# A change to a kernel

A Trainium2 kernel in Tile. Each change is traced through the code before it is run; then its result is given, and at the end why.

## The inputs

From the reference program:

~~~python
D_MODEL = 1024
BATCH = 1
SEQ = 512
DEPTH = 1
DEC_BATCH = 8
DEC_SEQ = 4
PAST_LEN = 256
PAGE_SIZE = 128
A_GROUPS = ((128, 1), (512, 4), (2048, 16))
A_HEADS_PER_GROUP = 4
A_HEADS = 12
A_HEAD_DIM = 128
A_WIDTH = A_HEADS * A_HEAD_DIM
A_OUT = A_HEADS_PER_GROUP * A_HEAD_DIM
A_BLOCK = 128
G_HEADS = 8
G_DK = 128
G_DV = 128
G_QK = G_HEADS * G_DK
G_V = G_HEADS * G_DV
G_CONV_CH = 2 * G_QK + G_V
G_CONV = 4
G_CHUNK = 64
N_BRANCH = 2
D_FF = 2816
NORM_EPS = 1e-6
IN_SIZES = (A_WIDTH, A_WIDTH, A_WIDTH, G_CONV_CH, G_V, G_HEADS, G_HEADS, N_BRANCH * D_MODEL)
IN_WIDTH = 3 * A_WIDTH + G_CONV_CH + G_V + 2 * G_HEADS + N_BRANCH * D_MODEL
kernel_name = 'hybrid_dilated_attn_gated_deltanet_step'
_drawn_inputs = setup_inputs
def setup_inputs(seed: int = 0) -> dict:
    key = jax.random.key(seed)
    ks = jax.random.split(key, 24)
    f32 = jnp.float32
    nrm = lambda k, shape, scale: jax.random.normal(k, shape, f32) * scale
    gain = lambda k, shape: 1.0 + 0.02 * jax.random.normal(k, shape, f32)
    wins = [min(w, PAST_LEN) for (w, _) in A_GROUPS]
    kv_shape = lambda wb: (DEPTH, DEC_BATCH, wb, 2, A_HEADS_PER_GROUP, A_HEAD_DIM)
    dt = jnp.exp(jax.random.uniform(ks[14], (DEPTH, G_HEADS), f32, math.log(1e-3), math.log(0.1)))
    return {
        'x_prompt': nrm(ks[0], (BATCH, SEQ, D_MODEL), 1.0),
        'x_sample': nrm(ks[1], (DEC_BATCH, DEC_SEQ, D_MODEL), 1.0),
        'cache_kv_w128': nrm(ks[2], kv_shape(wins[0]), 1.0),
        'cache_kv_w512': nrm(ks[3], kv_shape(wins[1]), 1.0),
        'cache_kv_w2048': nrm(ks[4], kv_shape(wins[2]), 1.0),
        'state_conv': nrm(ks[5], (DEPTH, DEC_BATCH, G_CONV - 1, G_CONV_CH), 1.0),
        'state_ssm': nrm(ks[6], (DEPTH, DEC_BATCH, G_HEADS, G_DK, G_DV), 0.1),
        'norm_ffn1': gain(ks[7], (DEPTH, D_MODEL)),
        'w_ffn1_gu': nrm(ks[8], (DEPTH, D_MODEL, 2 * D_FF), D_MODEL ** -0.5),
        'w_ffn1_down': nrm(ks[9], (DEPTH, D_FF, D_MODEL), D_FF ** -0.5),
        'norm_mix': gain(ks[10], (DEPTH, D_MODEL)),
        'w_in': nrm(ks[11], (DEPTH, D_MODEL, IN_WIDTH), D_MODEL ** -0.5),
        'conv_w': nrm(ks[12], (DEPTH, G_CONV, G_CONV_CH), G_CONV ** -0.5),
        'gdn_a_log': jnp.log(jax.random.uniform(ks[13], (DEPTH, G_HEADS), f32, 1.0, 16.0)),
        'gdn_dt_bias': dt + jnp.log(-jnp.expm1(-dt)),
        'gdn_norm': gain(ks[15], (DEPTH, G_DV)),
        'w_proj_a': nrm(ks[16], (DEPTH, A_OUT, D_MODEL), A_OUT ** -0.5),
        'w_proj_b': nrm(ks[17], (DEPTH, G_V, D_MODEL), G_V ** -0.5),
        'w_out': nrm(ks[18], (DEPTH, D_MODEL, D_MODEL), D_MODEL ** -0.5),
        'norm_ffn2': gain(ks[19], (DEPTH, D_MODEL)),
        'w_ffn2_gu': nrm(ks[20], (DEPTH, D_MODEL, 2 * D_FF), D_MODEL ** -0.5),
        'w_ffn2_down': nrm(ks[21], (DEPTH, D_FF, D_MODEL), D_FF ** -0.5),
        'norm_out': gain(ks[22], (D_MODEL,)),
    }
def setup_inputs(seed=0):
    import zlib
    import numpy as np
    out = dict(_drawn_inputs(seed))
    spreads = {}
    factors = {'norm_ffn1': 4.404,
     'gdn_norm': 47.125,
     'norm_ffn2': 7.503,
     'norm_out': 7.927,
     'cache_kv_w128': 6.884,
     'cache_kv_w512': 3.975,
     'cache_kv_w2048': 3.232}
    for name, (base, spread) in spreads.items():
        noise = np.random.default_rng([zlib.crc32(name.encode()), seed]).standard_normal(out[name].shape)
        drawn = base * np.exp(spread * noise) if base else spread * noise
        out[name] = __import__('jax').numpy.asarray(drawn.astype(out[name].dtype))
    for name, factor in factors.items():
        out[name] = (out[name] * factor).astype(out[name].dtype)
    return out
~~~

## The kernel

This version passes the check below. Parts that the changes do not touch are left out, as marked.

~~~python
import math
from contextlib import ExitStack
import ml_dtypes
import numpy as np
import concourse.bass as bass
import concourse.tile as tile
from concourse import mybir
F32 = mybir.dt.float32
F32R = mybir.dt.float32r
I32 = mybir.dt.int32
AF = mybir.ActivationFunctionType
ALU = mybir.AluOpType
AX = mybir.AxisListType
P = 128
DM = 1024
KT = 8
NPR = 512
NSA = 32
NT = 544
NH = 272
FT = 22
FB = 11
EPS = 1e-6
NEG = -1.0e30
SCALE = 128.0 ** -0.5
SLOPES = [2.0 ** (-8.0 * (i + 1) / 12.0) for i in range(12)]
DIL = (1, 4, 16)
GRP = 4
CHUNK = 8
RING = 4096
C_KA, C_VA, C_QKV, C_Z, C_B, C_A, C_GATE = 1536, 3072, 4608, 7680, 8704, 8712, 8720
CFG = dict(S=62, S2=4, G=4, G2=8, RAW=2, U3=3, H=10, HM=4, LA=4, LAG=3.0, SLACK=0.0, BANKS=3, PRE=4, LOV=("pa", "pb"), CV=0, WARM=6, W2=2, DUE=2, RES=0, RQ="gpsimd")
MIX_ORDER = [("p", 0), ("a", 0), ("p", 1), ("a", 1), ("p", 2), ("p", 3), ("a", 2), ("a", 3)]
MIX_ORDER += [("z", n) for n in range(6)] + [("t", 0), ("t", 1)] + [("z", n) for n in (6, 7)]
class Meter:
    def __init__(self, nc):
        self.t = dict.fromkeys(("vector", "scalar", "gpsimd", "tensor", "sync", "dma"), 0.0)
        self.ready, self.used = {}, {}
        self.step_end = 0.0
        for n in ("vector", "scalar", "gpsimd", "tensor", "sync"):
            setattr(self, n, Metered(self, getattr(nc, n), n))
    def note(self, eng, op, args, kw):
        outs = [kw[k] for k in ("out", "accum_out") if isinstance(kw.get(k), bass.AP)]
        ins = [v for k, v in kw.items() if k not in ("out", "accum_out") and isinstance(v, bass.AP)]
        pos = [a for a in args if isinstance(a, bass.AP)]
        if "out" in kw:
            ins += pos
        else:
            outs, ins = pos[:1] + outs, ins + pos[1:]
        n = max(math.prod(a.shape[1:]) for a in (outs + ins if eng == "vector" else outs))
        psum = any(a.space == bass.MemoryType.PSUM for a in ins)
        name = lambda a: a.tensor.name
        z = (0.0, eng)
        hold = [self.used.get(name(a), z) for a in outs]
        if op == "dma_start":
            hold = [d for d in hold if d[1] != eng]
        dep = max(d + self.lag(e, eng) for d, e in [self.ready.get(name(a), z) for a in ins] + hold)
        t0 = max(self.t[eng], dep)
        if op == "dma_start":
            self.t[eng] = t0 + (0.53 if eng == "sync" else 1.0)
# ... lines 61 to 83 left out
    def lag(src, dst):
        if src == dst:
            return {"vector": 0.13, "gpsimd": 0.06}.get(src, 0.0)
        if src == "tensor":
            return 0.2
        return 0.25 if dst == "tensor" else 0.14
    def when(self, a):
        return self.ready[a.tensor.name][0] + 0.25
class Metered:
    def __init__(self, meter, eng, name):
        self.meter, self.eng, self.name = meter, eng, name
    def __getattr__(self, op):
        f = getattr(self.eng, op)
        def call(*args, **kw):
            r = f(*args, **kw)
            self.meter.note(self.name, op, args, kw)
            return r
        return call
class Plan:
    def __init__(self):
        self.tiles = []
        self.ids = {}
    def tid(self, mat, k, c0):
        key = (mat, k, c0)
        if key not in self.ids:
            self.ids[key] = len(self.tiles)
            self.tiles.append(key)
        return self.ids[key]
    def col(self, mat, ks, c0):
        return [self.tid(mat, k, c0) for k in ks]
def stagger(n, tail, head=0):
    out = [(i, h) for h in range(2) for i in range(head)]
    for i in range(head, n - tail):
        out += [(i, 0), (i, 1)]
    out += [(i, h) for h in range(2) for i in range(n - tail, n)]
    return out
def make_plan():
    pl = Plan()
    units = []
    def ffn(which):
        gu, dn = f"w_ffn{which}_gu", f"w_ffn{which}_down"
        for b in range(2):
            order = stagger(FB, 0, 2 if b == 0 else 0) if (which, b) != (1, 0) else stagger(FB, 2, 2)
            for f, h in order:
                f += b * FB
                units.append(("g", which, f, h, pl.col(gu, range(KT), f * P)))
                units.append(("u", which, f, h, pl.col(gu, range(KT), (FT + f) * P)))
            for n, h in stagger(KT, 0 if b == 0 else 2 if which == 1 else 4):
                units.append(("d", which, b, n, h, pl.col(dn, range(b * FB, b * FB + FB), n * P)))
    def gates(n):
        for ab in range(2):
            for h in range(2):
                units.append(("gate", n, ab, h, pl.col("w_in", range(KT), C_GATE + ab * 1024 + n * P)))
# ... lines 137 to 155 left out
    for n0 in range(0, 8, 2):
        for n in (n0, n0 + 1):
            if ("t", n) not in MIX_ORDER:
                gates(n)
        for n, h in stagger(2, 2 if n0 == 6 else 0):
            units.append(("pa", n0 + n, h, pl.col("w_proj_a", range(4), (n0 + n) * P)))
            units.append(("pb", n0 + n, h, pl.col("w_proj_b", range(8), (n0 + n) * P)))
    for n, h in stagger(8, 2, 2):
        units.append(("wo", n, h, pl.col("w_out", range(8), n * P)))
    ffn(2)
    return pl, units
def consts():
    i = np.arange(P)
    ident = np.eye(P, dtype=np.float32)
    tri = (i[:, None] <= i[None, :]).astype(np.float32)
    negm = np.where(i[:, None] <= i[None, :], 0.0, NEG).astype(np.float32)
    blk4 = i // 4
    same = blk4[:, None] == blk4[None, :]
    tri_s = (same & (i[:, None] <= i[None, :])).astype(np.float32)
    neg_s = np.where(same & (i[:, None] <= i[None, :]), 0.0, NEG).astype(np.float32)
    ones_s = same.astype(np.float32)
    hb = (blk4[:, None] == np.arange(32)[None, :]).astype(np.float32)
    mb = ((i // 4 % 8)[:, None] == np.arange(8)[None, :]).astype(np.float32)
    mh = ((i // 32)[:, None] == np.arange(4)[None, :]).astype(np.float32)
    b32 = i // 32
    m1 = ((b32[:, None] % 2 == 1) & (b32[None, :] == b32[:, None] - 1)).astype(np.float32)
    m2 = ((i[:, None] >= 64) & (i[None, :] < 64)).astype(np.float32)
    one = np.ones((P, P), np.float32)
    nn = i[:, None] - i[None, :]
    t0 = [np.where(nn <= 0, -(nn + 128.0), NEG).astype(np.float32), np.where(nn >= 0, -1.0 * nn, NEG).astype(np.float32)]
    t1 = np.where(nn >= 0, -4.0 * nn, NEG).astype(np.float32)
    t2 = np.where((nn >= 0) & (nn % 4 == 0), -4.0 * nn, NEG).astype(np.float32)
    row = np.arange(P)
    b, s = row // 4 % 8, row % 4
# ... lines 190 to 195 left out
    nb, ns = np.arange(32) // 4, np.arange(32) % 4
    okb = nb[None, :] == b[:, None]
    n0 = np.where(okb & (ns[None, :] <= s[:, None]), -(s[:, None] - ns[None, :]), NEG)
    n1 = np.where(okb & (ns[None, :] == s[:, None]), 0.0, NEG)
    ts = np.concatenate([s0, s1, s2, n0, n1, n1], 1).astype(np.float32)
    cs = np.array([[SLOPES[4 * g + r // 32] / SCALE for g in range(3)] for r in row], np.float32)
    mats = np.concatenate([ident, tri, negm, tri_s, neg_s, ones_s, m1, m2, one, hb, mb, mh, cs], 1)
    at = np.concatenate(t0 + [t1, t2, ts], 1)
    eye32 = np.repeat(np.eye(32, dtype=np.float32).reshape(4, 256), 32, 0)
    return np.ascontiguousarray(mats), at.astype(ml_dtypes.bfloat16), np.ascontiguousarray(eye32)
def layer(tc, A):
    nc = tc.nc
    pl, units = make_plan()
    with ExitStack() as ctx:
        ctx.enter_context(tc.manual_schedule())
        cp = ctx.enter_context(tc.tile_pool(name="cp", bufs=1))
        sp = ctx.enter_context(tc.tile_pool(name="sp", bufs=1))
        pp = ctx.enter_context(tc.tile_pool(name="pp", bufs=1, space=bass.MemoryType.PSUM))
        dp = ctx.enter_context(tc.tile_pool(name="dp", bufs=1, space=bass.MemoryType.DRAM))
        b = Builder(tc, nc, A, pl, units, cp, sp, pp, dp)
        b.build()
        b.phase.close()
class Builder:
    def __init__(self, tc, nc, A, pl, units, cp, sp, pp, dp):
        self.tc, self.nc, self.A, self.pl, self.units = tc, Meter(nc), A, pl, units
        self.cp, self.sp, self.pp, self.dp = cp, sp, pp, dp
        self.uid = 0
        self.groups = {}
        self.raws = {}
        self.next_group = 0
        self.next_raw = 0
        self.side = []
        self.due, self.rings = {}, {}
        self.last = False
        self.busy = set()
        self.nps = 0
        self.in_mix = False
        self.plan_groups()
        self.live = 0
        self.banks = []
        self.phase = ExitStack()
        self.enter_phase("f1")
    def room(self, keeps):
        return max([v for v in self.rest.values() if keeps or v < 16], default=0)
    def need(self, n, keeps=False, room=None, spare=0):
        while self.live + n + (self.room(keeps) if room is None else room) + spare > CFG["S"]:
            yield "w"
        self.live += n
    def until(self, ok):
        k = 0
        while not ok():
            assert k < 20000 and self.side, self.stuck()
            self.force()
            k += 1
    def reserve(self, n):
        self.until(lambda: self.live + n + self.room(True) <= CFG["S"])
        self.live += n
    def free(self, n):
        self.live -= n
    def enter_phase(self, name):
        self.phase.close()
        self.phase = ExitStack()
        self.mp = self.phase.enter_context(self.tc.tile_pool(name=name, bufs=1))
    def nm(self, s):
        self.uid += 1
        return f"{s}_{self.uid}"
    def S(self, shape=(P, NT), dt=F32, name="s"):
        return self.sp.tile(list(shape), dt, tag="S", name=self.nm(name), bufs=CFG["S"])
    def S2(self, i, shape=(P, NT), dt=F32, name="s2"):
        return self.T(shape, dt, "S2", CFG["S2"], name) if i < CFG["S2"] else self.S(shape, dt, name)
    def ring(self, tag, bufs, t):
        names = self.rings.setdefault((id(self.phase), tag), [])
        names.append(t.tensor.name)
        if len(names) > bufs and names[-1 - bufs] in self.nc.used:
            self.nc.used[names[-1]] = self.nc.used[names[-1 - bufs]]
        return t
    def T(self, shape, dt=F32, tag="tiny", bufs=8, name=None):
        return self.ring(tag, bufs, self.mp.tile(list(shape), dt, tag=tag, name=self.nm(name or tag), bufs=bufs))
    def H(self, dt=F32):
        return self.T([P, NH], dt, "H", CFG["HM"] if self.in_mix else CFG["H"])
    def M(self, shape, dt=F32, name="m"):
        n = self.nm(name)
        return self.mp.tile(list(shape), dt, tag=n, name=n)
    def M4(self, name, shape, dt=F32):
        return self.T(shape, dt, name, 1)
    def U3(self, shape, dt=F32, name="u3"):
        return self.T(shape, dt, "U3", CFG["U3"], name)
    def C(self, shape, dt=F32, name="c"):
        n = self.nm(name)
        return self.cp.tile(list(shape), dt, tag=n, name=n)
    def mm_ps(self):
        self.nps += 1
        if not self.in_mix and self.nps % 8 > 2:
            return self.sd_ps()
        return self.ring("mm", 3, self.pp.tile([P, 512], F32, tag="mm", name=self.nm("mm"), bufs=3))
    def sd_ps(self):
        t = self.ring("sd", 5, self.pp.tile([P, 512], F32, tag="sd", name=self.nm("sd"), bufs=5))
        self.banks.append(t.tensor.name)
        return t
    def D(self, shape, name="d"):
        n = self.nm(name)
        return self.dp.tile(list(shape), F32, tag=n, name=n)
    def tt(self, out, a, b, op, eng=None):
        return (eng or self.nc.vector).tensor_tensor(out, a, b, op=op)
    def ts(self, out, a, s1, s2, op0, op1=None, eng=None):
        kw = {} if op1 is None else {"op1": op1}
        return (eng or self.nc.vector).tensor_scalar(out, a, s1, s2, op0=op0, **kw)
    def stt(self, out, a, s, b, op0, op1, eng=None):
        return (eng or self.nc.vector).scalar_tensor_tensor(out, a, s, b, op0=op0, op1=op1)
    def dma(self, out, a):
        return self.nc.sync.dma_start(out, a)
    def act(self, out, a, f, **kw):
        return self.nc.scalar.activation(out, a, f, **kw)
    def mm(self, out, lhsT, rhs, start=True, stop=True):
        return self.nc.tensor.matmul(out, lhsT, rhs, start=start, stop=stop)
    def tr(self, out, a):
        n = a.shape[0]
        return self.nc.tensor.transpose(out, a, self.ident[:n, :n])
    def rsqrt(self, out, v, tmp, steps):
        oi, vi = out.bitcast(I32), v.bitcast(I32)
        self.ts(oi, vi, 1, None, ALU.logical_shift_right)
        self.ts(oi, oi, -1, 0x5F1FFFF9, ALU.mult, ALU.add)
        for k in range(steps):
            a, b = (-0.703952253, 0.703952253 * 2.38924456) if k == 0 else (-0.5, 1.5)
            self.tt(tmp, out, out, ALU.mult)
            self.stt(tmp, tmp, a, v, ALU.mult, ALU.mult)
            self.stt(out, tmp, b, out, ALU.add, ALU.mult)
    def load_raw(self, upto):
        nch = self.A["in_W_dram"].shape[0]
        while self.next_raw <= min(upto, nch - 1):
            c = self.next_raw
            pool, tag, bufs = self.sp, "raw", CFG["RAW"]
            if c % 3 == 2 and not self.in_mix and c * CHUNK // GRP not in self.resident:
                pool, tag, bufs = self.mp, "raw2", 1
            r = self.ring(tag, bufs, pool.tile([P, CHUNK * P], F32, tag=tag, name=self.nm("raw"), bufs=bufs))
            getattr(self.nc, CFG["RQ"] if self.in_mix else "sync").dma_start(r, self.A["in_W_dram"][c])
            self.raws[c] = r
            self.next_raw += 1
    def plan_groups(self):
        self.last_use, self.resident = {}, set()
        first_pa = next(i for i, u in enumerate(self.units) if u[0] == "pa")
        first_ba = next(i for i, u in enumerate(self.units) if u[0] == "ba")
        for i, u in enumerate(self.units):
            for t in u[-1]:
                self.last_use[t // GRP] = i
                if first_ba <= i < first_pa:
                    self.resident.add(t // GRP)
        self.held = {"G": [], "G2": []}
    def split_next(self, ui):
        k = self.next_group
        c = k * GRP // CHUNK
        for tag, bufs in (("G2", CFG["G2"]), ("G", CFG["G"])):
            if tag == "G2" and (k in self.resident or self.in_mix):
                continue
            self.held[tag] = [g for g in self.held[tag] if self.last_use[g] >= ui]
            if len(self.held[tag]) < bufs:
                break
        else:
            return False
        self.held[tag].append(k)
        self.load_raw(c)
        o = (k * GRP % CHUNK) * P
        src = self.raws[c][:, o:o + GRP * P]
        pool = self.mp if tag == "G2" else self.sp
        t = self.ring(tag, bufs, pool.tile([P, 2, GRP * P], F32R, tag=tag, name=self.nm("G"), bufs=bufs))
        self.act(t[:, 0, :], src, AF.Copy)
        pool = self.in_mix and self.units[ui][0] not in CFG["LOV"]
        self.tt(t[:, 1, :], src, t[:, 0, :], ALU.subtract, self.nc.gpsimd if pool else None)
        self.groups[k] = t
        self.next_group += 1
        if self.next_group * GRP % CHUNK == 0:
            self.load_raw(c + CFG["RAW"] + (0 if self.in_mix else 1))
        return True
    def w(self, i):
        t = self.groups[i // GRP]
        o = (i % GRP) * P
        return t[:, 0, o:o + P], t[:, 1, o:o + P]
    def prefetch(self, ui):
        last = max(self.units[ui][-1]) // GRP
        while self.next_group <= last:
            ok = self.split_next(ui)
            assert ok, ("weights", ui, self.units[ui][0], self.held)
        ng = -(-len(self.pl.tiles) // GRP)
        while self.next_group <= min(last + CFG["LA"], ng - 1):
            if not self.split_next(ui):
                break
    def split(self, hi, lo, src, eng=None):
        self.act(hi, src, AF.Copy)
        self.tt(lo, src, hi, ALU.subtract, eng)
    def build(self):
        nc, A = self.nc, self.A
        self.x = [self.S(name="x") for _ in range(KT)]
        vec = self.C([P, A["in_vec_dram"].shape[1]], name="vec")
        mats = self.C([P, A["in_mats_dram"].shape[1]], name="mats")
        warm = self.H()
        nc.gpsimd.memset(warm, 0.0)
        self.act(warm[:, 0:1], warm[:, 1:2], AF.Square)
        nc.sync.dma_start(vec, A["in_vec_dram"])
        def load_x(h, ns):
            s = self.sl(h)
            for n in ns:
                (nc.gpsimd if n in (1, 3) and h == 0 else nc.sync).dma_start(self.x[n][:, s], A["in_x_dram"][:, n, s])
        load_x(0, range(4))
        self.load_raw(0)
        load_x(0, range(4, KT))
        self.load_raw(2)
        load_x(1, range(4))
        self.load_raw(2)
        ps = self.sd_ps()
        for _ in range(CFG["WARM"]):
            self.mm(ps[:, :NH], warm[:, 0:P], warm)
        names = ["ident", "tri", "negm", "tri_s", "neg_s", "ones_s", "m1", "m2", "ones"]
        for k, n in enumerate(names):
            setattr(self, n, mats[:, k * P:(k + 1) * P])
        o = len(names) * P
        self.hb, self.mb, self.mh, self.cs = (mats[:, o:o + 32], mats[:, o + 32:o + 40],
                                              mats[:, o + 40:o + 44], mats[:, o + 44:o + 47])
        self.wn = [vec[:, k * 8:(k + 1) * 8] for k in range(4)]
        self.cw = vec[:, 32:128]
        self.dtb, self.alog = vec[:, 128:162], vec[:, 162:196]
        self.gn = vec[:, 196:197]
        self.acc, self.r = [None, None], [None, None]
        self.xn = [(self.S(dt=F32R, name="xh"), self.S(dt=F32R, name="xl")) for _ in range(KT)]
        for n in range(KT):
            self.xw_tile(n, 0, 0)
            if n == 3:
                self.split_next(0)
                load_x(1, range(4, KT))
                nc.sync.dma_start(mats, A["in_mats_dram"])
        self.split_next(0)
        for n in range(KT):
            self.norm_acc(n, 0)
            if n == CFG["W2"]:
                self.split_next(0)
        for n in range(KT):
            self.xw_tile(n, 1, 0)
            if n == 3:
                self.split_next(0)
        for n in range(KT):
            self.norm_acc(n, 1)
        self.ts(self.cw, self.cw, 0.5, None, ALU.mult)
        self.ts(self.gn, self.gn, 0.5, None, ALU.mult)
        self.kernel_units()
    def sl(self, h):
        return slice(h * NH, (h + 1) * NH)
    def norm_acc(self, n, h):
        s = self.sl(h)
        if n == 0:
            self.acc[h] = [self.S([P, NH], name="acc")]
            self.act(self.acc[h][0], self.x[n][:, s], AF.Square)
        else:
            q = self.H()
            self.act(q, self.x[n][:, s], AF.Square)
            if self.last and n == KT - 1 and h == 1:
                self.acc[h].append(q)
            else:
                self.tt(self.acc[h][0], self.acc[h][0], q, ALU.add, self.nc.gpsimd)
        if self.last:
            self.act(self.x[n][:, s], self.x[n][:, s], AF.Copy, scale=self.wn[3][:, n:n + 1])
    def xw_tile(self, n, h, which):
        s = self.sl(h)
        if n == 0 and h == 0 and which:
            self.xn = []
        if len(self.xn) == n:
            self.xn.append((self.S(dt=F32R, name="xh"), self.S(dt=F32R, name="xl")))
        hi, lo = self.xn[n]
        w = self.wn[which][:, n:n + 1]
        self.act(hi[:, s], self.x[n][:, s], AF.Copy, scale=w)
        self.stt(lo[:, s], self.x[n][:, s], w, hi[:, s], ALU.mult, ALU.subtract)
    def norm_fin(self, h):
        ps = self.mm_ps()[:, :NH]
        acc = self.acc[h]
        for i, a in enumerate(acc):
            self.mm(ps, self.ones, a, i == 0, i == len(acc) - 1)
        self.acc[h] = None
        v, t = self.H(), self.H()
        self.r[h] = self.sp.tile([P, NH], F32, tag="r", name=self.nm("r"), bufs=2)
        self.ts(v, ps, 1.0 / DM, EPS, ALU.mult, ALU.add)
        self.rsqrt(self.r[h], v, t, 2)
        if self.last:
            self.store_y(h)
    def store_y(self, h):
        s = self.sl(h)
        for n in range(KT):
            f = self.H()
            self.tt(f, self.x[n][:, s], self.R(h), ALU.mult, self.nc.gpsimd if n % 3 == 2 else None)
            (self.nc.scalar if n % 2 and h else self.nc.sync).dma_start(self.A["out_y"][:, n, s], f)
    def unit(self, wids, rhs, h, w=NH):
# ... lines 484 to 494 left out
        return ps
    def spawn(self, gen, ready=0.0):
        self.side.append([gen, ready, "tensor"])
    def step(self, g):
# ... lines 499 to 505 left out
        g[1], g[2] = m.step_end, "tensor"
        if wait in ("vector", "scalar", "gpsimd"):
            g[2] = wait
        elif wait == "w":
            g[1], g[2] = m.t["tensor"] + 0.3, "w"
        elif wait is not None:
            g[1] = max(g[1], m.when(wait))
    def pump(self):
        t = self.nc.t
        for g in list(self.side):
            now, e = t["tensor"], g[2]
            lim = now + CFG["LAG"]
            if e == "tensor":
                ok = (g[1] <= now + CFG["SLACK"] and max(t["vector"], t["scalar"]) < lim and
                      sum(u > now for u in self.psum_used()) <= CFG["BANKS"])
            elif e == "w":
                ok = g[1] <= now
            else:
                ok = t[e] < lim and g[1] - 0.2 <= max(now, t[e])
            if ok:
                self.step(g)
    def psum_used(self):
        self.banks = [b for b in self.banks[-8:]]
        return [self.nc.used.get(b, (0.0, ""))[0] for b in self.banks]
    def force(self):
        g = min(self.side, key=lambda g: g[1])
        self.nc.t["tensor"] = max(self.nc.t["tensor"], g[1])
        self.side.remove(g)
        self.side.append(g)
        self.step(g)
    def stuck(self):
        return [(g[0].gi_code.co_name, g[0].gi_frame.f_lineno, g[1]) for g in self.side], self.live, self.busy, self.heads
    def drain_side(self):
        self.until(lambda: not self.side)
    def kernel_units(self):
        nu = len(self.units)
        self.h = {}
        self.gsum = {}
        pend = []
        for ui, u in enumerate(self.units):
            self.prefetch(ui)
            pend.append(getattr(self, "u_" + u[0])(*u[1:]))
            if ui == 3:
                self.norm_fin(0)
            if ui == 6:
                self.norm_fin(1)
            if ui < 3 or ui in (4, 5):
                continue
            self.run_d()
            for e in pend:
                e()
            pend = []
            self.pump()
    def run_d(self):
        for h in list(self.due):
            self.due[h] -= 1
            if self.due[h] <= 0:
                self.norm_due(h)
    def norm_due(self, h):
        if h in self.due:
            del self.due[h]
            self.norm_fin(h)
    def R(self, h):
        self.norm_due(h)
        return self.r[h]
    def u_g(self, which, f, h, wids):
        ps = self.unit(wids, self.xn, h)
        def evac():
            self.gr, self.gt = self.H(), self.H()
            self.tt(self.gr, ps, self.R(h), ALU.mult)
            self.act(self.gt, self.gr, AF.Tanh, scale=0.5)
        return evac
    def u_u(self, which, f, h, wids):
        pu, s = self.unit(wids, self.xn, h), self.sl(h)
        def evac():
            if f not in self.h:
                self.h[f] = tuple(self.S2(2 * (f % FB) + k, dt=F32R, name="hh") for k in range(2))
            hi, lo = self.h[f]
            g, t = self.gr, self.gt
            self.stt(t, t, 1.0, g, ALU.add, ALU.mult)
            self.tt(t, t, self.R(h), ALU.mult)
            self.tt(t, t, pu, ALU.mult)
            self.split(hi[:, s], lo[:, s], t)
        return evac
    def after_x(self, n, h, which):
        self.last = which == 3
        self.norm_acc(n, h)
        if which < 3:
            self.xw_tile(n, h, which)
        if n == KT - 1:
            self.due[h] = 1 if self.last else CFG["DUE"]
# ... lines 597 to 599 left out
        def evac():
            self.stt(self.x[n][:, s], ps, 0.25, self.x[n][:, s], ALU.mult, ALU.add)
            if b == 1:
                self.after_x(n, h, 1 if which == 1 else 3)
                if (n, h) == (KT - 1, 1):
                    self.h = {}
                    if which == 1:
                        self.enter_mix()
                    else:
                        self.norm_due(1)
        return evac
    def enter_mix(self):
        nc, A = self.nc, self.A
# ... lines 613 to 617 left out
        self.in_mix = True
        self.live = 16 + 1 + 2
        self.bas = self.S(name="bas")
        self.busy.add("gating")
        self.scat = self.M([P, 2, 3, P], name="scat")
        self.smp = self.M([P, 3, 4, 3, NSA], name="smp")
        self.convout = self.M([P, 24, 27], name="convout")
# ... lines 625 to 629 left out
        self.oad = self.D([4, P, NPR], "oad")
        self.hd = {}
        self.gates = {}
        self.rest, self.convs, self.turns = {}, [0, 0], [0, 0]
# ... lines 634 to 636 left out
        at = self.M([P, 1056], mybir.dt.bfloat16, name="at")
        self.dma(at, A["in_at_dram"])
        self.t0, self.t12, self.tsm = at[:, 0:256], [at[:, 256:384], at[:, 384:512]], at[:, 512:1056]
    def u_ba(self, h, wids):
        ps = self.unit(wids, self.xn, h)
        def evac():
            self.tt(self.bas[:40, self.sl(h)], ps[:40], self.R(h)[:40], ALU.mult)
            if h == 1:
                self.spawn(self.gating())
        return evac
    def u_z(self, n, h, wids):
        if h == 0:
            self.z_load(n)
            if n + 1 < 8 and n != 5:
                self.z_load(n + 1)
        ps, s = self.unit(wids, self.xn, h), self.sl(h)
        def evac():
            if h == 0:
                self.oBs.append((self.S(dt=F32R, name="oh"), self.S(dt=F32R, name="ol")))
            z, t = self.H(), self.H()
            self.tt(z, ps, self.R(h), ALU.mult)
            self.act(t, z, AF.Tanh, scale=0.5)
            self.stt(z, t, 1.0, z, ALU.add, ALU.mult)
            self.tt(z, z, self.ob[n][:, s], ALU.mult)
            hi, lo = self.oBs[n]
            self.split(hi[:, s], lo[:, s], z)
            if h == 1:
                del self.ob[n]
                self.free(1)
        return evac
    def z_load(self, n):
        if n in self.ob:
            return
        self.until(lambda: {n // 2, ("s", n // 4)} <= self.heads)
        self.reserve(3)
        self.ob[n] = t = self.S(name="ob")
        self.dma(t[:, :NPR], self.od[n])
        self.dma(t[:, NPR:NT], self.ods[n // 4, :, (n % 4) * 32:(n % 4) * 32 + 32])
# ... lines 675 to 693 left out
    def u_gdn(self, hd, t, h, wids):
        nc = self.nc
        ps = self.unit(wids, self.xn, h)
        def evac():
            ct = t * 8 + hd
            if h == 0:
                self.until(lambda: self.convs[1] - self.convs[0] < 2 + CFG["CV"])
                self.U = self.U3([P, 571], name="U")
                U = self.U
                nc.vector.memset(U[:, 0:3], 0.0)
                us = U[:, 515:571].rearrange("p (b s) -> p b s", s=7)
                nc.vector.tensor_copy(us[:, :, 0:3], self.convout[:, ct, 3:27].rearrange("p (b s) -> p b s", s=3))
                self.tt(U[:, 3:275], ps, self.R(h), ALU.mult)
                return
            U = self.U
            us = U[:, 515:571].rearrange("p (b s) -> p b s", s=7)
            self.tt(U[:, 275:515], ps[:, :240], self.R(h)[:, :240], ALU.mult)
            b4 = lambda a: a.rearrange("p (b s) -> p b s", s=4)
            self.tt(us[:, :, 3:7], b4(ps[:, 240:272]), b4(self.R(h)[:, 240:272]), ALU.mult)
            self.spawn(self.conv(U, hd, t, self.convs[1]))
            self.convs[1] += 1
        return evac
    def conv(self, U, hd, t, turn):
# ... lines 717 to 734 left out
        tsm = th[:, 515:571].rearrange("p (b s) -> p b s", s=7)[:, :, 0:4]
        hg, hh = divmod(hd, 4)
        o = self.scat[:, hg, t, hh * 32:hh * 32 + 32].rearrange("p (b s) -> p b s", s=4)
        e = self.hd.setdefault(hd, {})
        yield "vector"
        if t < 2:
# ... lines 741 to 750 left out
        self.convs[0] += 1
        if t == 2:
            if hd % 2 == 1:
                self.rest[hd - 1] = 16
                self.spawn(self.gdn_pair(hd - 1))
            if hd % 4 == 3:
                self.spawn(self.gdn_sample(hd // 4))
    def gating(self):
        nc, A = self.nc, self.A
        bas = self.bas
        sd = self.D([16, NSA], "basd")
        self.dma(sd[0:8], bas[0:8, NPR:NT])
        self.dma(sd[8:16], bas[32:40, NPR:NT])
        ps = self.sd_ps()
        for c in range(4):
            self.tr(ps[:, c * 40:c * 40 + 40], bas[:40, c * P:(c + 1) * P])
        LB, LA = self.M([P, 34], name="LB"), self.M([P, 34], name="LA")
        v = ps[:, :160].rearrange("p (c h) -> p h c", c=4)
        nc.vector.tensor_copy(LB[:, :32].rearrange("p (h c) -> p h c", c=4), v[:, 0:8, :])
        nc.vector.tensor_copy(LA[:, :32].rearrange("p (h c) -> p h c", c=4), v[:, 32:40, :])
        bas = self.bas = None
        self.free(1)
        sf = sd.rearrange("h t -> (h t)")
        for k, L in ((0, LB), (1, LA)):
            self.dma(L[:, 32:34], sf[k * 256:(k + 1) * 256].rearrange("(g r) -> r g", g=2))
        yield LA
        c34 = lambda n: self.M([P, 34], name=n)
        self.beta = c34("beta")
        self.act(self.beta, LB, AF.Tanh, scale=0.5)
# ... lines 780 to 827 left out
    def bcast_rows(self, out, r0, n):
        src = self.gtd[r0:r0 + n, :].rearrange("a b -> (a b)").rearrange("(o f) -> o f", o=1)
        self.dma(out, src.to_broadcast([P, n * P]))
# ... lines 831 to 843 left out
    def gdn_pair(self, h0):
        nc, A = self.nc, self.A
        H = [h0, h0 + 1]
# ... lines 847 to 850 left out
        R = {}
        while "gating" in self.busy:
            yield "w"
        yield from self.need(10, room=max(6, self.room(False)))
# ... lines 855 to 889 left out
        B, AT = {}, {}
# ... lines 891 to 932 left out
        yield from self.need(6, room=0)
        self.rest[h0] = 0
        Y = {}
# ... lines 936 to 941 left out
        yield Y[H[1]]
        blk = lambda a: a.rearrange("p c (b t f) -> p c b t f", t=2, f=32)
        ev, odd = lambda a: blk(a)[:, :, :, 0, :], lambda a: blk(a)[:, :, :, 1, :]
        pc = lambda ps, i: ps[:, i * 256:i * 256 + 256].rearrange("p (c b f) -> p c b f", c=4, f=32)
        X, Pm = {}, {}
        for h in H:
            X[h], Pm[h] = self.S([P, 4, P], name="X"), self.S([P, 4, P], name="Pm")
            pg.memset(Pm[h], 0.0)
            nc.vector.transpose(X[h].rearrange("p c f -> p (c f)"), Y[h].rearrange("p c f -> p (c f)"))
        yield
        ps = self.sd_ps()
        for i, h in enumerate(H):
            for c in range(4):
                self.mm(pc(ps, i)[:, c], B[h][:, c, :], ev(X[h])[:, c])
            self.tt(ev(Pm[h]), pc(ps, i), ev(self.m1.unsqueeze(1).to_broadcast([P, 4, P])), ALU.mult)
        yield
        ps = self.sd_ps()
        for i, h in enumerate(H):
            for c in range(4):
                self.mm(pc(ps, i)[:, c], Pm[h][:, c, :], odd(Y[h])[:, c])
            self.tt(odd(Y[h]), odd(Y[h]), pc(ps, i), ALU.subtract)
            nc.vector.transpose(X[h][32:64, :, 0:32], Y[h][0:32, :, 32:64])
        yield
        ps = self.sd_ps()
        lo, up = slice(0, 64), slice(64, P)
        q8 = lambda a: a.rearrange("p (i c f) -> p i c f", i=2, f=64)
        for i, h in enumerate(H):
            for c in range(4):
                self.mm(q8(ps[up])[:, i, c], B[h][:, c, up], X[h][:, c, lo])
        X = Pm = None
        Q = self.S([P, 512], name="Q")
        self.act(Q[up], ps[up], AF.Copy)
        yield
        ps = self.sd_ps()
        for i, h in enumerate(H):
            for c in range(4):
                self.mm(q8(ps[lo])[:, i, c], q8(Q[up])[:, i, c], Y[h][up, c, up])
            self.tt(Y[h][lo, :, up], Y[h][lo, :, up], q8(ps[lo])[:, i], ALU.subtract)
        yield
        Q = None
        self.busy.discard("lev")
        self.free(6)
        o = vk
        os = self.T([P, 8], F32, "os", 2)
# ... lines 986 to 1022 left out
        yield from self.need(2, room=0)
# ... lines 1024 to 1043 left out
    def head_norm(self, os, rq, k):
        v, r, t = (self.T([P, 16], F32, "nrm", 16)[:, :k] for _ in range(3))
        self.ts(v, os[:, :k], 1.0 / P, EPS, ALU.mult, ALU.add)
        self.rsqrt(r, v, t, 3)
        f = self.T([P, 8], F32, "nrmk", 16)[:, :k]
        self.tt(f, r, rq, ALU.mult)
        return f
    def gdn_sample(self, hg):
        nc, A = self.nc, self.A
# ... lines 1053 to 1059 left out
        R = self.T([P, P], F32, "sR", 1)
# ... lines 1061 to 1081 left out
        BA = self.T([P, 2, P], F32, "sBA", 1)
# ... lines 1083 to 1086 left out
        def load(b):
            t = self.S([P, 4, P], name="st")
            self.dma(t.rearrange("p a b -> p (a b)"), A["in_ssm_dram"][hg, b])
            return t
        yield from self.need(5, spare=CFG["RES"])
# ... lines 1092 to 1166 left out
        nc, A = self.nc, self.A
        ps = self.unit(wids, self.xn, h)
        def evac():
            if h == 0:
                self.until(lambda: self.turns[1] - self.turns[0] < 2)
                self.av = self.S([P, 4, P], name="av")
            lo, w = (0, NH) if h == 0 else (NH, 240)
            r = self.R(h)[:, :w]
            if g == 0:
                self.tt(self.av.rearrange("p a b -> p (a b)")[:, lo:lo + w], ps[:, :w], r, ALU.mult)
            else:
                rn = lambda a: a.rearrange("p (n r) -> p r n", r=4)
                self.tt(self.av[:, :, lo // 4:(lo + w) // 4], rn(ps[:, :w]), rn(r), ALU.mult)
            if h == 0:
                return
            self.tt(self.smp[:, t, j, g, :], ps[:, 240:272], self.R(h)[:, 240:272], ALU.mult)
            hd = 4 * g + j
            av = self.av
            if t < 2:
                self.dma(self.qd[j, t, g].rearrange("p (r n) -> p r n", r=4), av)
            else:
                no = self.turns[1]
                self.turns[1] += 1
                def turn():
                    while self.turns[0] < no:
                        yield "w"
                    pt, vn = self.sd_ps(), self.S([P, NPR], name="vn")
                    for c in range(4):
                        self.tr(pt[:, c * P:(c + 1) * P], av[:, c, :])
                    self.act(vn, pt, AF.Copy)
                    self.dma(self.qd[j, 2, g], vn)
                    self.turns[0] += 1
                    if g == 2:
                        self.spawn(self.attn_slot(j))
                        self.spawn(self.attn_sample(j))
                self.spawn(turn(), self.nc.when(av))
            if t:
                self.dma(A["out_kv"][t - 1, hd].rearrange("p (r n) -> p r n", r=4), av)
            if (j, g, t) == (3, 2, 2):
                self.dma(A["out_conv"], self.convout)
                self.dma(A["out_smp"], self.smp.rearrange("p t j g k -> p (t j g k)"))
                self.spawn(self.fin_a())
        return evac
    def attn_slot(self, j):
        nc = self.nc
        pg = nc.gpsimd
        yield from self.need(9, spare=CFG["RES"])
        def load(t, g):
            a = self.S([P, NPR], name="qkv")
            self.dma(a, self.qd[j, t, g])
            return a
# ... lines 1218 to 1255 left out
        X = self.T([P, 2, 2, 2, 4], F32, "ast", 2)
# ... lines 1257 to 1276 left out
        nm, f = (self.T([P, 2, 4], F32, "ast1", 2) for _ in range(2))
# ... lines 1278 to 1294 left out
        def turn(blocks):
            ps, pT = self.sd_ps(), self.S([P, 4, P], name="pT")
            for n, (s, e, u) in enumerate(blocks):
                self.tr(ps[:, bl(n)], s[:, e, bl(u)])
            n = len(blocks) * P
            self.act(pT.rearrange("p a b -> p (a b)")[:, :n], ps[:, :n], AF.Copy)
            return pT
        order = [(i, kt) for i in range(4) for kt in (i - 1, i) if kt >= 0]
        at = lambda i, kt: (s0[i // 2], i % 2, 1 - i + kt)
# ... lines 1304 to 1328 left out
        nc, A = self.nc, self.A
# ... lines 1330 to 1337 left out
        def load():
            if todo:
                kv, g, i = todo.pop(0)
                t = self.S([P, 512], name="cache")
                self.dma(t, A[f"in_{kv}c{g}_dram"][j, i])
                q.append(t)
# ... lines 1344 to 1356 left out
        pa = self.sd_ps()
# ... lines 1358 to 1367 left out
        pb = self.sd_ps()
# ... lines 1369 to 1431 left out
    def u_gate(self, n, ab, h, wids):
        ps = self.unit(wids, self.xn, h)
        def evac():
            if h == 0:
                if self.in_mix:
                    self.reserve(1)
                self.gates[n, ab] = self.S(name="gate")
            t = self.gates[n, ab][:, self.sl(h)]
            self.tt(t, ps, self.R(h), ALU.mult)
            self.act(t, t, AF.Tanh, scale=0.5)
        return evac
    def u_pa(self, n, h, wids):
        if (n, h) == (0, 0):
            self.drain_side()
            self.enter_phase("f2")
            self.in_mix = False
            self.m = []
        ps = self.unit(wids, self.oAs, h)
        def evac():
            t = self.gates[n, 0][:, self.sl(h)]
            self.stt(t, t, 1.0, ps, ALU.add, ALU.mult)
        return evac
# ... lines 1454 to 1456 left out
        def evac():
            t, t2 = self.gates[n, 0][:, s], self.gates[n, 1][:, s]
            if h == 1:
                del self.gates[n, 0], self.gates[n, 1]
            self.stt(t2, t2, 1.0, ps, ALU.add, ALU.mult)
            self.tt(t, t, t2, ALU.add)
            if h == 0:
                self.m.append(tuple(self.S2(2 * n + k, dt=F32R, name="mh") for k in range(2)))
            hi, lo = self.m[n]
            self.split(hi[:, s], lo[:, s], t)
            if (n, h) == (7, 1):
                self.xn = self.oAs = self.oBs = None
                self.x = [self.S(name="x") for _ in range(KT)]
                for i in range(KT):
                    self.dma(self.x[i], self.xd[:, i, :])
        return evac
    def u_wo(self, n, h, wids):
        s = self.sl(h)
        ps = self.unit(wids, self.m, h)
        def evac():
            self.stt(self.x[n][:, s], ps, 0.5, self.x[n][:, s], ALU.mult, ALU.add)
            self.after_x(n, h, 2)
        return evac
def device_inputs(inp):
# ... lines 1481 to 1487 left out
    W = np.zeros((nch, P, CHUNK, P), np.float32)
    mats = {n: np.asarray(inp[n])[0] for n in
            ("w_ffn1_gu", "w_ffn1_down", "w_in", "w_proj_a", "w_proj_b", "w_out", "w_ffn2_gu", "w_ffn2_down")}
# ... lines 1491 to 1510 left out
    cs = np.asarray(inp["state_conv"])[0]
# ... lines 1512 to 1525 left out
OUTS = {
# ... lines 1527 to 1548 left out
def kernel(**inputs):
# ... lines 1550 to 1553 left out
    A = {n: nc.dram_tensor(n, a.shape, mybir.dt.from_np(a.dtype), kind="ExternalInput").ap() for n, a in arrays.items()}
    for i, (n, s) in enumerate(OUTS.items()):
        A[n] = nc.dram_tensor(f"out_{i}_dram", s, F32, kind="ExternalOutput").ap()
# ... lines 1557 to 1562 left out
~~~

## The check

Each version is built for the chip and then run in the instruction-level simulator with its race detector on. The run must end, and the outputs must be finite and agree with the reference within bounds. A version can fail by a data race, a semaphore race, a deadlock, NaN or inf, wrong values, a read of memory that it has not written, or a refusal by the build. The simulator fills memory that was never written with NaN and refuses most reads of bytes that still belong to an earlier tile. Tile gives a tile its slot at its first write; tiles of one tag take their slots in the order in which the code first writes them, while other ready work may be reordered; a deadlock over slots is found when the kernel is built. The race detector takes semaphore waits and drains, with what follows from them, as order. Queue order serves between TensorE's matmuls and transposes, except in the row-tile case below; on another engine it does not order a compute instruction's write after an earlier compute instruction's read, whatever the distance. It also counts as data races, when nothing orders them, two engines on one PSUM bank and 32-partition quadrant, reads included; two matmuls from different row tiles of one tiling mode into one bank and quadrant; and two Pool instructions in which different Q7 cores both read or both write the same 16 partitions, the cores being counted from each operand's start partition. A wait on an engine's compute instruction covers its earlier compute instructions. Most reads of SBUF or PSUM bytes last written under another tensor's name are refused, padding included.

## Change 1, to the kernel above

~~~diff
--- before.py
+++ after.py
@@ -29,9 +29,9 @@
 CHUNK = 8
 RING = 4096
 C_KA, C_VA, C_QKV, C_Z, C_B, C_A, C_GATE = 1536, 3072, 4608, 7680, 8704, 8712, 8720
-CFG = dict(S=62, S2=4, G=4, G2=8, RAW=2, U3=3, H=10, HM=4, LA=4, LAG=3.0, SLACK=0.0, BANKS=3, PRE=4, LOV=("pa", "pb"), CV=0, WARM=6, W2=2, DUE=2, RES=0, RQ="gpsimd")
-MIX_ORDER = [("p", 0), ("a", 0), ("p", 1), ("a", 1), ("p", 2), ("p", 3), ("a", 2), ("a", 3)]
-MIX_ORDER += [("z", n) for n in range(6)] + [("t", 0), ("t", 1)] + [("z", n) for n in (6, 7)]
+CFG = dict(S=62, S2=4, G=4, G2=8, RAW=2, U3=3, H=10, HM=4, LA=4, LAG=3.0, SLACK=0.0, BANKS=3, PRE=4, LOV=("pa", "pb"), CV=0, WARM=4, EP=8, DUE=2, RES=0, RQ="gpsimd")
+MIX_ORDER = [("p", 0), ("a", 0), ("p", 1), ("p", 2), ("a", 1), ("p", 3), ("a", 2), ("a", 3)]
+MIX_ORDER += [("z", n) for n in range(6)] + [("t", n) for n in range(4)] + [("z", n) for n in (6, 7)]
 class Meter:
     def __init__(self, nc):
         self.t = dict.fromkeys(("vector", "scalar", "gpsimd", "tensor", "sync", "dma"), 0.0)
@@ -179,7 +179,6 @@
     mh = ((i // 32)[:, None] == np.arange(4)[None, :]).astype(np.float32)
     b32 = i // 32
     m1 = ((b32[:, None] % 2 == 1) & (b32[None, :] == b32[:, None] - 1)).astype(np.float32)
-    m2 = ((i[:, None] >= 64) & (i[None, :] < 64)).astype(np.float32)
     one = np.ones((P, P), np.float32)
     nn = i[:, None] - i[None, :]
     t0 = [np.where(nn <= 0, -(nn + 128.0), NEG).astype(np.float32), np.where(nn >= 0, -1.0 * nn, NEG).astype(np.float32)]
@@ -199,7 +198,7 @@
     n1 = np.where(okb & (ns[None, :] == s[:, None]), 0.0, NEG)
     ts = np.concatenate([s0, s1, s2, n0, n1, n1], 1).astype(np.float32)
     cs = np.array([[SLOPES[4 * g + r // 32] / SCALE for g in range(3)] for r in row], np.float32)
-    mats = np.concatenate([ident, tri, negm, tri_s, neg_s, ones_s, m1, m2, one, hb, mb, mh, cs], 1)
+    mats = np.concatenate([ident, tri, negm, tri_s, neg_s, ones_s, m1, one, hb, mb, mh, cs], 1)
     at = np.concatenate(t0 + [t1, t2, ts], 1)
     eye32 = np.repeat(np.eye(32, dtype=np.float32).reshape(4, 256), 32, 0)
     return np.ascontiguousarray(mats), at.astype(ml_dtypes.bfloat16), np.ascontiguousarray(eye32)
@@ -223,7 +222,7 @@
         self.groups = {}
         self.raws = {}
         self.next_group = 0
-        self.next_raw = 0
+        self.next_raw = self.top = 0
         self.side = []
         self.due, self.rings = {}, {}
         self.last = False
@@ -341,7 +340,7 @@
                 if first_ba <= i < first_pa:
                     self.resident.add(t // GRP)
         self.held = {"G": [], "G2": []}
-    def split_next(self, ui):
+    def split_next(self, ui, pool=None):
         k = self.next_group
         c = k * GRP // CHUNK
         for tag, bufs in (("G2", CFG["G2"]), ("G", CFG["G"])):
@@ -356,10 +355,11 @@
         self.load_raw(c)
         o = (k * GRP % CHUNK) * P
         src = self.raws[c][:, o:o + GRP * P]
-        pool = self.mp if tag == "G2" else self.sp
-        t = self.ring(tag, bufs, pool.tile([P, 2, GRP * P], F32R, tag=tag, name=self.nm("G"), bufs=bufs))
+        mem = self.mp if tag == "G2" else self.sp
+        t = self.ring(tag, bufs, mem.tile([P, 2, GRP * P], F32R, tag=tag, name=self.nm("G"), bufs=bufs))
         self.act(t[:, 0, :], src, AF.Copy)
-        pool = self.in_mix and self.units[ui][0] not in CFG["LOV"]
+        if pool is None:
+            pool = self.in_mix and self.units[ui][0] not in CFG["LOV"]
         self.tt(t[:, 1, :], src, t[:, 0, :], ALU.subtract, self.nc.gpsimd if pool else None)
         self.groups[k] = t
         self.next_group += 1
@@ -376,8 +376,9 @@
             ok = self.split_next(ui)
             assert ok, ("weights", ui, self.units[ui][0], self.held)
         ng = -(-len(self.pl.tiles) // GRP)
-        while self.next_group <= min(last + CFG["LA"], ng - 1):
-            if not self.split_next(ui):
+        self.top = max(self.top, last)
+        while ui >= 3 and self.next_group <= min(self.top + CFG["LA"], ng - 1):
+            if not self.split_next(ui, True if ui < CFG["EP"] else None):
                 break
     def split(self, hi, lo, src, eng=None):
         self.act(hi, src, AF.Copy)
@@ -394,7 +395,7 @@
         def load_x(h, ns):
             s = self.sl(h)
             for n in ns:
-                (nc.gpsimd if n in (1, 3) and h == 0 else nc.sync).dma_start(self.x[n][:, s], A["in_x_dram"][:, n, s])
+                (nc.gpsimd if (n, h) == (1, 0) else nc.sync).dma_start(self.x[n][:, s], A["in_x_dram"][:, n, s])
         load_x(0, range(4))
         self.load_raw(0)
         load_x(0, range(4, KT))
@@ -404,7 +405,7 @@
         ps = self.sd_ps()
         for _ in range(CFG["WARM"]):
             self.mm(ps[:, :NH], warm[:, 0:P], warm)
-        names = ["ident", "tri", "negm", "tri_s", "neg_s", "ones_s", "m1", "m2", "ones"]
+        names = ["ident", "tri", "negm", "tri_s", "neg_s", "ones_s", "m1", "ones"]
         for k, n in enumerate(names):
             setattr(self, n, mats[:, k * P:(k + 1) * P])
         o = len(names) * P
@@ -416,23 +417,19 @@
         self.gn = vec[:, 196:197]
         self.acc, self.r = [None, None], [None, None]
         self.xn = [(self.S(dt=F32R, name="xh"), self.S(dt=F32R, name="xl")) for _ in range(KT)]
-        for n in range(KT):
-            self.xw_tile(n, 0, 0)
-            if n == 3:
-                self.split_next(0)
-                load_x(1, range(4, KT))
-                nc.sync.dma_start(mats, A["in_mats_dram"])
-        self.split_next(0)
-        for n in range(KT):
-            self.norm_acc(n, 0)
-            if n == CFG["W2"]:
-                self.split_next(0)
-        for n in range(KT):
-            self.xw_tile(n, 1, 0)
-            if n == 3:
-                self.split_next(0)
-        for n in range(KT):
-            self.norm_acc(n, 1)
+        def seq(f, h, after):
+            for n in range(KT):
+                f(n, h)
+                for pool in after.get(n, ()):
+                    self.split_next(0, pool)
+        xw = lambda n, h: self.xw_tile(n, h, 0)
+        seq(xw, 0, {3: (0,), 5: (1,), 7: (0, 1)})
+        load_x(1, range(4, KT))
+        nc.sync.dma_start(mats, A["in_mats_dram"])
+        self.split_next(0, 0)
+        seq(self.norm_acc, 0, {2: (0,), 5: (0, 0)})
+        seq(xw, 1, {})
+        seq(self.norm_acc, 1, {})
         self.ts(self.cw, self.cw, 0.5, None, ALU.mult)
         self.ts(self.gn, self.gn, 0.5, None, ALU.mult)
         self.kernel_units()
@@ -545,16 +542,15 @@
         for ui, u in enumerate(self.units):
             self.prefetch(ui)
             pend.append(getattr(self, "u_" + u[0])(*u[1:]))
-            if ui == 3:
-                self.norm_fin(0)
-            if ui == 6:
-                self.norm_fin(1)
-            if ui < 3 or ui in (4, 5):
+            if ui in (3, 6):
+                self.norm_fin(ui // 3 - 1)
+            if ui not in (3, 6) and ui < 6:
                 continue
             self.run_d()
-            for e in pend:
+            n = 4 if ui == 3 else len(pend)
+            for e in pend[:n]:
                 e()
-            pend = []
+            pend = pend[n:]
             self.pump()
     def run_d(self):
         for h in list(self.due):
@@ -642,7 +638,7 @@
         def evac():
             self.tt(self.bas[:40, self.sl(h)], ps[:40], self.R(h)[:40], ALU.mult)
             if h == 1:
-                self.spawn(self.gating())
+                self.spawn(self.gating(), self.nc.when(self.bas))
         return evac
     def u_z(self, n, h, wids):
         if h == 0:
@@ -754,7 +750,7 @@
                 self.rest[hd - 1] = 16
                 self.spawn(self.gdn_pair(hd - 1))
             if hd % 4 == 3:
-                self.spawn(self.gdn_sample(hd // 4))
+                self.spawn(self.gdn_sample(hd // 4), self.nc.when(self.scat))
     def gating(self):
         nc, A = self.nc, self.A
         bas = self.bas
@@ -953,12 +949,14 @@
         for i, h in enumerate(H):
             for c in range(4):
                 self.mm(pc(ps, i)[:, c], B[h][:, c, :], ev(X[h])[:, c])
+        for i, h in enumerate(H):
             self.tt(ev(Pm[h]), pc(ps, i), ev(self.m1.unsqueeze(1).to_broadcast([P, 4, P])), ALU.mult)
         yield
         ps = self.sd_ps()
         for i, h in enumerate(H):
             for c in range(4):
                 self.mm(pc(ps, i)[:, c], Pm[h][:, c, :], odd(Y[h])[:, c])
+        for i, h in enumerate(H):
             self.tt(odd(Y[h]), odd(Y[h]), pc(ps, i), ALU.subtract)
             nc.vector.transpose(X[h][32:64, :, 0:32], Y[h][0:32, :, 32:64])
         yield
@@ -976,6 +974,7 @@
         for i, h in enumerate(H):
             for c in range(4):
                 self.mm(q8(ps[lo])[:, i, c], q8(Q[up])[:, i, c], Y[h][up, c, up])
+        for i, h in enumerate(H):
             self.tt(Y[h][lo, :, up], Y[h][lo, :, up], q8(ps[lo])[:, i], ALU.subtract)
         yield
         Q = None
~~~

### Trace

1. The hunks, in order.
 - `CFG`: `WARM` 6 to 4, `W2` dropped, `EP=8` added. `MIX_ORDER`: `("p",2)` goes before `("a",1)`, and `("t",n)` now covers n 0..3.
 - `consts` and `names`: the 128 columns of `m2` go.
 - `split_next`: a `pool` argument; the memory pool variable is renamed `mem`.
 - `prefetch`: looks ahead from `self.top`, only for ui >= 3, with Pool subtracts below ui 8.
 - `load_x`: x tile 3 half 0 moves to sync.
 - `build`: `seq` emits the early splits; later x and mats loads move.
 - `kernel_units`: rewritten conditions.
 - `gating` and `gdn_sample` spawn with a ready time.
 - `gdn_pair`: three loops become matmuls first, vector work after.

2. Constants. `mats` is allocated as `A["in_mats_dram"].shape[1]` wide. Eight names of 128 columns give o = 1024, then hb 32, mb 8, mh 4, cs 3, the concatenation order of the new `consts`. Is `self.m2` still read? No printed line reads it; parts of `gdn_pair`, `gdn_sample` and `token_norms` are left out. `CFG["W2"]` had one printed reader, which the diff removes.

3. Early splits. `seq(xw, 0, {3: (0,), 5: (1,), 7: (0, 1)})` makes groups 0, 1, 2, 3; `self.split_next(0, 0)` makes 4; `norm_acc` makes 5, then 6 and 7. That is 8 groups, and G2 has 8. `0` is not None, so it selects vector; `1` selects gpsimd. The gpsimd operands are SBUF, with no PSUM among them, so they are legal.

4. Raw slots at the start. Chunks 0 and 1 take "raw", chunk 2 takes "raw2". After group 1, `load_raw(0+2+1)` writes chunk 3 into chunk 0's slot, whose readers (groups 0 and 1) are already emitted. Chunk 4 follows group 3, chunk 5 (raw2) follows group 5, chunk 6 follows group 7. Could sync stall for ever on chunk 3? It waits for splits 0 and 1, which need chunk 0 and, by engine order, x half 0. Those loads precede it: `load_x(0,...)` is issued before any of this. The later `load_x(1, range(4,KT))` is needed only by `seq(xw, 1, {})`, emitted after it. No cycle.

5. First reads. Half 1 of x tiles 4..7 is loaded before `seq(xw, 1, {})`; `mats` is loaded before `norm_fin(0)` reads `self.ones`. Both writers carry the same tile name as the reader.

6. Prefetch. Units 0..3 use groups 0-1, 2-3, 4-5, 6-7; units 4..7 reuse them for half 1. At ui 3, top = 7 and groups 8..11 are asked for. G2 holds 8 groups whose last uses are 4..7, so all four go to G, which has 4. At ui 4..7 next_group is 12 > 11, so nothing happens. At ui 8, top = 9; the held filter drops 0..7, and 12 and 13 enter G2 after their old readers were emitted. Can the mandatory assert fail because more is prefetched? When `next_group <= last`, every held group is older than the needed one, so lookahead has not displaced it.

7. `kernel_units`. For ui 0,1,2,4,5 it continues. At 3, `norm_fin(0)` runs, n = 4 and `pend` has exactly 4; at 6, `norm_fin(1)` runs and three evacs go out. PSUM demand and the `gr`/`gt` pairing stay as before: g, u, g, u, then g, u, g, with ui 7 reading ui 6's pair.

8. Chunk phase at the f2 entry. FFN1 has 352 + 176 = 528 tiles. The mix has 1 + 24 + 36 + 8 + 8 = 77 columns, 616 tiles, so pa starts at tile 1144, group 286, chunk 143. At the last z, groups 286 and 287 are split; at pa, 288 and 289, loading up to chunk 146 into "raw" while in mix. At pb, finishing chunk 145 calls `load_raw(148)`: 147 takes 145's slot, but 148 % 3 = 1 also wants "raw" while 146 is unread.
 Does this hang? Chunk 148 sits on sync until groups 292 and 293 are split. Group 292 is split in that same prefetch, 293 at pa(1,0). Those splits run on scalar and vector and need chunk 146, already loaded. No sync DMA queued behind 148 feeds them; the x reload comes only at n = 7. The same pattern occurs at the end of FFN1, where chunk 65 done loads 68 into "raw" with 66 and 67 unread, so the shape also resolves there through the later splits. The stall ends.

9. Slots of tag S. Gates in mix grow from 4 to 8, each through `self.reserve(1)`. Static holds after z5: 16 xn + 2 + 12 oBs + 8 gates = 38, and with z6 and z7 at most 44 of 62. That leaves 18, above the 9 of `attn_slot` and the 10 + 6 of a pair; `room(True)` keeps 16 back while a pair waits. In f2: 16 + 16 + 8 (taking oAs as 8) + 8 = 48 before `m` grows. The needs of `attn_sample` and `fin_a` are left out.

10. Order p1, p2, a1. The conv counter `self.convs[1] - self.convs[0] < 2` still bounds U; two adjacent p entries already occurred with p2, p3. Attention turns are counted by `turns`, independent of pairs.

11. Ready times. `when` reads `ready[a.tensor.name]`. `bas` was just written through the metered vector engine, and `when(av)` passes a tile in the same way. The writer of `scat` is in left-out lines of `conv`, where `o` is a slice of it; any metered write records the name.

12. `gdn_pair` loops. Matmuls of both heads write disjoint 256-column halves of one bank; each is a single start matmul, and the Trainium skill's PSUM page says `first_mm` clears bits, not data, so head 0's result survives head 1's start. The vector reads then follow all writes, and Tile orders the same bank between engines. Is any matmul fed by a moved vector result? Stage 2 reads `Pm`, fully written before the yield; its `odd(Y[h])` reads precede the subtracts, per head as before. Stage 4 reads `Y[h][up, c, up]` and writes `Y[h][lo, :, up]`, disjoint partitions. The values are unchanged.

13. Weighing. Nothing printed fails. The riskiest new access is the chunk 148 load waiting on chunk 146, closed by `self.load_raw(c)` finding 146 already loaded and the split of 292 and 293 running on other engines. The remaining risk is slot accounting with four more gates and the unseen uses of `m2` and `scat`. The forecast is a pass.

Verdict before the run: it passes the check (chance of passing: 77 in 100).

### Result

The version passed the check.

## Why change 1 passed

A near version deadlocked:

~~~text
DeadlockException: Deadlock detected!
Tile raw_96_533 (needed by I-534, InstDMACopy from kernel.py::98) is waiting for a slot of tag 'raw' of pool 'sp' (bufs=2); all of that tag's slots are held by raw_51_200, raw_64_299.
Tile mm_77_448 (needed by I-449, InstMatmult from kernel.py::98) is waiting for a slot of tag 'mm' of pool 'pp' (bufs=3); all of that tag's slots are held by mm_60_243, mm_61_268, mm_76_423.
If the tiles on a line above must be live at the same time, raise bufs= for their tag or give some of them another tag.
  line 1556, in kernel: with tile.TileContext(nc) as tc:
~~~

From that version to this one (the hunks that bear on the fault; 4 others are left out):

~~~diff
--- before.py
+++ after.py
@@ -542,14 +543,13 @@
             self.prefetch(ui)
             pend.append(getattr(self, "u_" + u[0])(*u[1:]))
-            if ui == 5:
-                self.norm_fin(0)
-            if ui == 6:
-                self.norm_fin(1)
-            if ui < 6:
+            if ui in (3, 6):
+                self.norm_fin(ui // 3 - 1)
+            if ui not in (3, 6) and ui < 6:
                 continue
             self.run_d()
-            for e in pend:
+            n = 4 if ui == 3 else len(pend)
+            for e in pend[:n]:
                 e()
-            pend = []
+            pend = pend[n:]
             self.pump()
     def run_d(self):
~~~

The easiest place to break is the start of `kernel_units`, where evacuations are held back while "mm" has `bufs=3`. `mm_ps` returns an "mm" bank outside the mix unless `self.nps % 8 > 2`, so calls 1, 2, 8 and 9 use "mm" (taking each unit as one call; `unit` is left out).

The near version emitted no evacuation before ui 6. Units 0 to 5 are calls 1 to 6, `norm_fin(0)` is 7, unit 6 is 8, and `norm_fin(1)` is 9: a fourth live "mm" tile. That matches mm_77 waiting on mm_60, mm_61 and mm_76. The evacuation freeing mm_60 is vector work emitted after `norm_fin(1)`'s own vector read of mm_77, so neither can start.

Here `if ui in (3, 6):` runs `norm_fin(0)` at ui 3 as call 5, an "sd" bank, and `for e in pend[:n]:` with n = 4 evacuates units 0 to 3. Those are all half 0, needing only `R(0)`. Calls 1 and 2 are then freed before call 9. The passing kernel did the same with `if ui == 3:` and `if ui < 3 or ui in (4, 5):`. The raw_96 line is likely a consequence, with splits queued behind the stalled engine.

The rule, from code and message: a slot must be released by work not queued behind its waiter.

On a chip. No chip run of this version is shown, and a pass in the simulator leaves that open.

The trace in hindsight. The forecast was right. One clause of step 4 is too strong: `seq(self.norm_acc, 1, {})` reads half 1 of x tiles 4 to 7 as well as `seq(xw, 1, {})`, but it too is emitted after the load, so the conclusion stands. Step 7 is the deciding one: four evacuations at ui 3, three at ui 6. It rightly says PSUM demand is as before, but never counts "mm" calls, so the limit of three is not tested. Steps 3, 6 and 8 recount correctly: 8 early groups, lookahead to 11 and then 13, 1144 tiles before pa. The pass settles in the simulator the doubts over `self.m2`, `when(self.scat)` and the S slots for four more gates. Steps 2, 9 and 11 rested partly on left-out lines.

To carry over. When a change alters how long matmul evacuations are held back, number the PSUM allocations per tag up to the first evacuation, norms included, and compare the live count with `bufs`. Check that the releasing read is not queued behind work that waits for the new tile.
